# A change to a kernel

A Trainium2 kernel in raw Bass. Each change is traced through the code before it is run; then its result is given, and at the end why.

## The inputs

From the reference program:

~~~python
D_MODEL = 1024
BATCH = 1
SEQ = 1024
DEPTH = 2
CTX_LEN = 256
GRID_W = 64
HEAD_DIM = 64
A_Q_HEADS = 8
A_KV_HEADS = 2
A_GROUP = A_Q_HEADS // A_KV_HEADS
WINDOW = 128
ATTN_BLOCK = 128
ROPE_BASE = 10000.0
GLA_HEADS = 4
GLA_DK = 64
GLA_DV = 128
GLA_RANK = 16
GLA_TAU = 16.0
GLA_CHUNK = 64
A_Q_W = A_Q_HEADS * HEAD_DIM
A_KV_W = A_KV_HEADS * HEAD_DIM
GLA_K_W = GLA_HEADS * GLA_DK
GLA_V_W = GLA_HEADS * GLA_DV
EVEN_SPLITS = (A_Q_W, A_KV_W, A_KV_W, GLA_K_W, GLA_K_W, GLA_V_W, GLA_V_W, 2 * GLA_RANK)
EVEN_IN = sum(EVEN_SPLITS)
MIX_W = A_Q_W + GLA_V_W
CONV_W = 3
N_GROUPS = 4
EXPERTS_PER_GROUP = 8
N_EXPERTS = N_GROUPS * EXPERTS_PER_GROUP
TOP_K = 2
D_EXPERT = 512
MOE_BLOCK = 128
N_EVEN = (DEPTH + 1) // 2
N_ODD = DEPTH // 2
DEEPNORM_ALPHA = (2.0 * DEPTH) ** 0.25
DEEPNORM_BETA = (8.0 * DEPTH) ** -0.25
LN_EPS = 1e-5
RMS_EPS = 1e-6
kernel_name = 'hybrid_dit_swa_gla_shortconv_hmoe'
_drawn_inputs = setup_inputs
def setup_inputs(seed: int = 0) -> dict:
    key = jax.random.key(seed)
    ks = jax.random.split(key, 25)
    D = D_MODEL
    def nrm(k, shape, s):
        return jax.random.normal(k, shape, jnp.float32) * s
    return {
        'x': nrm(ks[0], (BATCH, SEQ, D), 1.0),
        'c': nrm(ks[1], (BATCH, D), 1.0),
        'ctx': nrm(ks[2], (BATCH, CTX_LEN, D), 1.0),
        'c_ctx': nrm(ks[3], (D,), 1.0),
        'w_in_even': nrm(ks[4], (N_EVEN, D, EVEN_IN), D ** -0.5),
        'w_out_even': nrm(ks[5], (N_EVEN, MIX_W, D), MIX_W ** -0.5 * DEEPNORM_BETA),
        'attn_sink': nrm(ks[6], (N_EVEN, A_Q_HEADS), 1.0),
        'gla_wa2': nrm(ks[7], (N_EVEN, 2, GLA_RANK, GLA_K_W), GLA_RANK ** -0.5),
        'gla_ba': nrm(ks[8], (N_EVEN, 2, GLA_K_W), 0.1),
        'gla_norm_w': 1.0 + nrm(ks[9], (N_EVEN, GLA_V_W), 0.02),
        'w_in_odd': nrm(ks[10], (N_ODD, D, 3 * D), D ** -0.5),
        'conv_w': nrm(ks[11], (N_ODD, CONV_W, D), CONV_W ** -0.5),
        'conv_b': nrm(ks[12], (N_ODD, D), 0.02),
        'w_out_odd': nrm(ks[13], (N_ODD, D, D), D ** -0.5 * DEEPNORM_BETA),
        'ada_w': nrm(ks[14], (DEPTH, D, 6 * D), 0.5 * D ** -0.5),
        'ada_b': nrm(ks[15], (DEPTH, 6 * D), 0.02),
        'ln_w': 1.0 + nrm(ks[16], (DEPTH, 2, D), 0.02),
        'ln_b': nrm(ks[17], (DEPTH, 2, D), 0.02),
        'router_wg': nrm(ks[18], (DEPTH, D, N_GROUPS), D ** -0.5),
        'router_bg': nrm(ks[19], (DEPTH, N_GROUPS), 0.01),
        'router_we': nrm(ks[20], (DEPTH, D, N_EXPERTS), D ** -0.5),
        'router_be': nrm(ks[21], (DEPTH, N_EXPERTS), 0.01),
        'moe_w1': nrm(ks[22], (DEPTH, N_EXPERTS, D, D_EXPERT), D ** -0.5),
        'moe_w3': nrm(ks[23], (DEPTH, N_EXPERTS, D, D_EXPERT), D ** -0.5),
        'moe_w2': nrm(ks[24], (DEPTH, N_EXPERTS, D_EXPERT, D), D_EXPERT ** -0.5 * DEEPNORM_BETA),
    }
def setup_inputs(seed=0):
    import zlib
    import numpy as np
    out = dict(_drawn_inputs(seed))
    spreads = {}
    factors = {'ctx': 7.578,
     'c_ctx': 4.34,
     'attn_sink': 64.0,
     'gla_wa2': 6.463,
     'gla_ba': 8.0,
     'gla_norm_w': 64.0,
     'conv_b': 21.867,
     'ada_b': 3.816,
     'router_bg': 58.212,
     'router_be': 56.04}
    for name, (base, spread) in spreads.items():
        noise = np.random.default_rng([zlib.crc32(name.encode()), seed]).standard_normal(out[name].shape)
        drawn = base * np.exp(spread * noise) if base else spread * noise
        out[name] = __import__('jax').numpy.asarray(drawn.astype(out[name].dtype))
    for name, factor in factors.items():
        out[name] = (out[name] * factor).astype(out[name].dtype)
    return out
~~~

## The kernel

This version passes the check below. Parts that the changes do not touch are left out, as marked.

~~~python
from contextlib import ExitStack
import numpy as np
import concourse.bass as bass
from concourse import mybir
D, SEQ, CTX, DEPTH = 1024, 1024, 256, 2
P = 128
NT, NTC = SEQ // P, (SEQ + CTX) // P
KC = D // P
EVEN_IN = 2336
Q0, K0, V0, GQ0, GK0, GV0, R0, G0 = 0, 512, 640, 768, 1024, 1280, 1792, 2304
HEADS, HD = 8, 64
GH, DV = 4, 128
NE, NG, DE = 32, 4, 512
# ... lines 14 to 53 left out
ALPHA = (2.0 * DEPTH) ** 0.25
# ... lines 55 to 104 left out
def program(nc, T, out):
    f32, i32 = mybir.dt.float32, mybir.dt.int32
    ALU, ACT, AX = mybir.AluOpType, mybir.ActivationFunctionType, mybir.AxisListType
    MUL, ADD, SUB, MAX, MIN = ALU.mult, ALU.add, ALU.subtract, ALU.max, ALU.min
    ctx = ExitStack()
    with ctx:
        sems = {}
        def S(name):
            if name not in sems:
                sems[name] = ctx.enter_context(nc.semaphore(name))
            return sems[name]
        def sb(name, shape, dt=f32):
            return ctx.enter_context(nc.sbuf_tensor(name, shape, dt))
# ... lines 118 to 125 left out
            def wait(self):
                self.eng.wait_ge(self.sem, self.n)
        bigA = sb("bigA", [P, 24576])
# ... lines 129 to 131 left out
        gate = sb("gate", [P, 2, D])
        lnwb = sb("lnwb", [P, 2 * D])
        lnw, lnb = lnwb[:, 0:D], lnwb[:, D:]
# ... lines 135 to 139 left out
        ints = sb("ints", [P, 226], i32)
        banks = [ctx.enter_context(nc.psum_tensor(f"bank{b}", [P, 1024], f32)) for b in range(4)]
        def bank(b, n=1):
            return banks[b // 2][:, (b % 2) * 512:(b % 2 + n) * 512]
        def cc(name):
            lo, hi = C_AT[name]
            return cst[:, lo:hi]
        ident = cc("ident")
        def at(big, off, *shape):
            n = int(np.prod(shape))
            v = big[:, off:off + n]
            if len(shape) == 1:
                return v
            names = "abcd"[:len(shape)]
            return v.rearrange(f"p ({' '.join(names)}) -> p {' '.join(names)}", **dict(zip(names[1:], shape[1:])))
        def wide(ap, shape):
            return ap.to_broadcast(shape)
        smoff = [0]
        def col(n):
            smoff[0] += n
            assert smoff[0] <= 512
            return small[:, smoff[0] - n:smoff[0]]
        craw = col(16).rearrange("p (s k) -> p s k", s=2)
        condx = col(16).rearrange("p (s k) -> p s k", s=2)
        modc = col(32).rearrange("p (m k s) -> p m k s", m=2, k=KC)
        modx = col(80).rearrange("p (r k) -> p r k", k=KC)
        biasc = col(96).rearrange("p (l m k) -> p l m k", l=2, k=KC)
        sink, nsink = col(8), col(8)
        nmin, rsum, rden = (col(6).rearrange("p (j g) -> p j g", j=3) for _ in range(3))
        dlx = col(16).rearrange("p (j s r c) -> p j s r c", j=2, s=2, r=2)
        ms = col(32)
        rms = col(32)
        bn6 = col(24).rearrange("p (j s) -> p j s", j=2)
# ... lines 173 to 178 stand in the diff
        gidx = ints[:, 100:102]
        sidx = ints[:, 102:104]
# ... lines 181 to 184 left out
        h_dram = [nc.dram_tensor(f"h_rows{l}", [SEQ, D], f32, kind="Internal").ap() for l in range(DEPTH)]
        y_dram = [nc.dram_tensor(f"y_rows{l}", [ROWS, D], f32, kind="Internal").ap() for l in range(DEPTH)]
        proj = at(bigA, 0, NTC, EVEN_IN)
# ... lines 188 to 200 left out
        hh = at(bigC, 0, NT, D)
# ... lines 202 to 207 left out
        prT = at(bigB, 4096, 2, 2, 640)
        unit_p = at(bigB, 6656, 2, 2, P)
# ... lines 210 to 216 stand in the diff
        w2_at = [w.rearrange("p (k n) -> p k n", k=DE // P // 2) for w in wslot]
        w13_over = [at(bigA, 4096 * n, KC, 512) for n in range(2)]
        w2_over = at(bigA, 8192, DE // P, D)
        xg = at(bigB, 0, 2, D)
        xT = at(bigB, 2048, 2, KC, P)
        yo = at(bigB, 4096, 2, D)
# ... lines 223 to 225 left out
        rbias = at(bigB, 8480, NG + NE)
# ... lines 227 to 232 left out
        zt1 = at(bigA, 16384, 2, D)
# ... lines 234 to 246 left out
        u1T = at(bigB, 0, KC, SEQ)
# ... lines 248 to 293 left out
        def mod_of(l, sub, s=0):
            if l == 0 and sub == 0:
# ... lines 296 to 301 stand in the diff
        def _(sp):
            def load(dst, src, name, **how):
                sp.dma_start(dst, src, **how).then_inc(S(name), 16)
            def x_tile(t):
                if t >= 3:
                    sp.wait_ge(S("u_T"), t - 2)
                src = T["x"][0, t * P:(t + 1) * P, :] if t < NT else T["ctx"][0, (t - NT) * P:(t - NT + 1) * P, :]
                load(xring[t % 3], src, f"x_in{t % 3}")
            load(craw[:, 0, :], T["c"].rearrange("o (p k) -> (o p) k", k=KC), "cond_in")
            load(craw[:, 1, :], T["c_ctx"].rearrange("(p k) -> p k", k=KC), "cond_in")
            ada_k = [T["ada_w"][l].rearrange("(p k) n -> p k n", k=KC) for l in range(DEPTH)]
# ... lines 313 to 343 left out
            load(cst[:, C_FIRST:], T["const_f"][:, C_FIRST:], "const_in")
            sp.wait_ge(S("wa2_zero"), 1)
            load(wa2x[0:16, 0:256], T["gla_wa2"][0, 0], "wa2_in")
            load(wa2x[16:32, 256:512], T["gla_wa2"][0, 1], "wa2_in")
            load(wa2x[32:33, :], T["gla_ba"][0].rearrange("(o d) n -> o (d n)", o=1), "wa2_in")
            load(sink, T["attn_sink"][0:1, :].to_broadcast([P, HEADS]), "wa2_in")
            for m in range(3):
                load(convp[:, m, :], T["conv_w"][0, m].rearrange("(c p) -> p c", p=P), "wa2_in",
# ... lines 352 to 357 stand in the diff
            for n in range(30, 40):
                ada_part(n)
# ... lines 360 to 362 left out
            load(normw[:, :], T["gla_norm_w"][0:1, :].to_broadcast([P, GH * DV]), "wa2_in")
            def ln_params(l, j):
                load(lnw, T["ln_w"][l, j:j + 1, :].to_broadcast([P, D]), "ln_in")
                load(lnb, T["ln_b"][l, j:j + 1, :].to_broadcast([P, D]), "ln_in")
            w_a = T["w_out_even"][0, 0:512].rearrange("(g r d) n -> g d r n", g=2, d=HD)
# ... lines 368 to 378 left out
            for t in range(NT):
                if t >= 2:
                    sp.wait_ge(S("res"), t - 1)
# ... lines 382 to 386 left out
            for l in range(DEPTH):
                for t in range(NT):
                    sp.wait_ge(S("ln"), 2 * l * NT + t + 1)
                    sp.dma_start(h_dram[l][t * P:(t + 1) * P, :], hh[:, t]).then_inc(S("h_out"), 16)
                ln_params(l, 1)
                for n, (m, h, q) in enumerate(PIECES):
# ... lines 393 to 403 left out
                    src = T[("moe_w1", "moe_w3", "moe_w2")[m]][l].rearrange("e (p h k) n -> p e h (k n)", p=P, h=2)[:, :, h]
                    if q < 2:
                        src = src[:, q, :]
                    else:
                        e = sp.value_load(order[0:1, q:q + 1], min_val=0, max_val=NE - 1)
                        src = src[:, bass.ds(e, 1), :].squeeze(1)
# ... lines 410 to 417 left out
                with sp.Fori(0, OVER // 2) as i:
                    with sp.If(2 * i < n_over):
                        for o in (2 * i, 2 * i + 1):
                            e = sp.value_load(ov[0:1, bass.ds(o, 1)], min_val=0, max_val=NE - 1)
                            for m, name in enumerate(("moe_w1", "moe_w3", "moe_w2")):
                                src = T[name][l].rearrange("e (p k) n -> p e (k n)", p=P)
# ... lines 424 to 440 left out
                if l == DEPTH - 1:
                    for t in range(NT):
                        sp.wait_ge(S("ln"), (2 * l + 1) * NT + t + 1)
                        sp.dma_start(out[0, t * P:(t + 1) * P, :], hh[:, t]).then_inc(S("out_done"), 16)
                    sp.wait_ge(S("out_done"), 16 * NT)
                    return
                sp.wait_ge(S("ln"), 2 * NT)
# ... lines 448 to 462 left out
        def _(pe):
            mm, tp = nc.tensor.matmul, nc.tensor.transpose
# ... lines 465 to 522 left out
            def side(t):
# ... lines 524 to 531 left out
                if t < NT:
                    pe.wait_ge(S("rope"), t + 1)
                    for r in range(4):
                        for g in range(2):
                            mm(bank(b)[HD * g:HD * g + HD, r * P:(r + 1) * P],
# ... lines 537 to 539 left out
                        tp(bank(b + 1)[:, (2 + r) * P:(3 + r) * P], proj[:, t, GQ0 + r * P:GQ0 + (r + 1) * P], ident)
# ... lines 541 to 547 stand in the diff
                pe.wait_ge(S("k_ev"), NTC)
                if lo:
                    pe.wait_ge(S("gate_d"), lo)
                for n in range(lo, hi):
                    mm(bank(3 + n - lo), lowT[0:33, gate_order[n], :], wa2x[:, :], start=True, stop=True)\
# ... lines 553 to 584 left out
            def probs_T(p, g):
# ... lines 586 to 592 left out
                for k, t in keys:
                    dst = bank(1)[:, P + k * P:2 * P + k * P] if k < 3 else bank(3)[:, P + (k - 3) * P:2 * P + (k - 3) * P]
# ... lines 595 to 702 left out
            for slot in range(SLOTS_ALL):
# ... lines 704 to 710 left out
                    values(slot - 3)
# ... lines 712 to 718 stand in the diff
                    pe.wait_ge(S("tile_d"), n)
                transposes(hh[:, t], 6).then_inc(S("tile_T"), 1)
            def logits(l, t):
# ... lines 722 to 737 stand in the diff
                if t >= 2:
                    pe.wait_ge(S("res"), NT + t - 1)
                for n in range(2):
# ... lines 741 to 751 stand in the diff
                    pe.wait_ge(S("mix_a"), t)
# ... lines 753 to 755 left out
            def mixed_product(t):
                def half(k0, lhs):
                    for n in range(2):
# ... lines 759 to 765 stand in the diff
                    pe.wait_ge(S("pt_a"), 2 * PAIRS)
                    pe.wait_ge(S("pt_d"), 2 * PAIRS)
                else:
                    if t >= 2:
                        pe.wait_ge(S("res"), t - 1)
                half(0, proj[:, t, 0:512].rearrange("p (k i) -> p k i", k=4))
# ... lines 772 to 774 left out
                    pe.wait_ge(S("wout_g"), 16)
# ... lines 776 to 789 stand in the diff
                rank = bank(2)[:, 0:NT * NE]
                mm(rank, cc("strict"), chosen, start=True, stop=False, skip_group_check=True)
                for t in range(NT - 1):
                    src = chosen[:, t * NE:(t + 1) * NE].unsqueeze(1)
                    mm(rank[:, (t + 1) * NE:].rearrange("p (t e) -> p t e", e=NE), cc("ones"),
                       wide(src, [P, NT - 1 - t, NE]), start=False, stop=(t == NT - 2), skip_group_check=True)
                for t in range(NT):
                    last = mm(bank(3)[:, 0:NE], cc("ones"), chosen[:, t * NE:(t + 1) * NE], start=(t == 0),
# ... lines 798 to 873 left out
            def conv_chunk(i, j):
                c = 2 * i + j
                pe.wait_ge(S(f"wc_in{j}"), 48 * (i + 1))
                for half in range(2):
                    pe.wait_ge(S("conv_a"), 2 * c + half + 1)
                    pe.wait_ge(S("conv_d"), 2 * c + half + 1)
# ... lines 880 to 884 left out
            def combined(l, t):
# ... lines 886 to 888 left out
                if t >= 2:
                    pe.wait_ge(S("nrm"), NT * (2 * l + 1) + t - 1)
                for n in range(2):
                    cols_n = slice(n * 512, (n + 1) * 512)
                    dst = bank(4 + 2 * (t % 2) + n)
                    mm(dst, alpha_i[:, :], hback[:, t % 2, cols_n], start=True, stop=False)
                    for k in range(2):
# ... lines 896 to 902 stand in the diff
                if t >= 2:
                    pe.wait_ge(S("tile_a"), n - 1)
                    pe.wait_ge(S("tile_d"), n - 1)
                transposes(hh[:, t], 2 * (t % 2)).then_inc(S("tile_T"), 1)
            moe(0)
            gate_rows(2, diag1[:, 0], 0)
# ... lines 909 to 917 stand in the diff
            with pe.Fori(0, KC // 2) as i:
                for j in range(2):
                    conv_chunk(i, j)
            pe.wait_ge(S("z_ok"), KC + 2)
# ... lines 922 to 928 stand in the diff
                combined(1, t)
        @block.scalar
        def _(act):
            A = Steps(act, "act_step")
            go = nc.scalar.activation
            def modulated(dst, b, mod, done, k0=0, k1=4):
                shift, scale = mod
                for k in range(k0, k1):
                    last = go(dst[:, k, :], bank(b + k // 4)[:, (k % 4) * P:(k % 4 + 1) * P], ACT.Identity,
                              bias=shift[:, k:k + 1], scale=scale[:, k:k + 1])
                last.then_inc(S(done), 1)
            def gate_row(n, j, b):
                act.wait_ge(S("gate_rows"), n + 1)
                dst = gate[:, j, :].rearrange("p (q k) -> p k q", k=KC)
# ... lines 943 to 946 left out
            go(condx, craw, ACT.Exp, scale=-1.0).then_inc(S("cond_a"), 1)
            act.wait_ge(S("ada_mm"), 1)
            go(mrow, bank(0), ACT.Copy).then_inc(S("cond_a"), 1)
            act.wait_ge(S("cond_ok"), 2)
            def u_tile(t):
                act.wait_ge(S("u_T"), t + 1)
                dst, mod = uT[:, :, t * P:(t + 1) * P], mod_of(0, 0, int(t >= NT))
# ... lines 954 to 958 left out
            for n, (g, t) in enumerate(units):
                if by_act(n):
                    lo, w = unit_cols(g, t)
                    act.wait_ge(S("proj_mm"), n + 1)
                    go(proj[:, t, lo:lo + w], bank(n % 3)[:, 0:w], ACT.Copy).then_inc(S("proj_a"), 1)
# ... lines 964 to 968 left out
                if 0 <= n - side_from < NT:
                    t = n - side_from
                    act.wait_ge(S("side_T"), t + 1)
                    go(proj[:, t, 0:512], bank(4 + 2 * (t % 2)), ACT.Copy).then_inc(S("q_ev"), 1)
                if n == last_unit[3]:
                    for t in range(NT):
# ... lines 975 to 977 left out
                        go(r_gate, r_gate, ACT.Silu).then_inc(S("r_silu"), 1)
                if n in lots:
# ... lines 980 to 989 left out
                    for home in homes:
                        go(home, home, ACT.Ln, bias=1.0).then_inc(S("gate_ln"), 1)
# ... lines 992 to 998 left out
            def probs_out(p, g):
# ... lines 1000 to 1003 left out
                go(prT[:, p % 2, g, lo:384], bank(1)[:, P + lo:512], ACT.Copy).then_inc(S("pt_a"), 1)
            def decays(n, lat):
# ... lines 1006 to 1017 left out
                go(exp_rest[:, :, :].rearrange("p s k -> p (s k)"), bank(6), ACT.Exp).then_inc(S("g_rest"), 1)
            for slot in range(SLOTS_ALL):
# ... lines 1020 to 1025 left out
                if 3 <= slot < PAIRS + 3 and (slot - 3) % 4 == 3:
                    n = (slot - 3) // 4
                    act.wait_ge(S("pv_mm"), slot - 2)
                    go(proj[:, n, 0:512], bank(4), ACT.Copy).then_inc(S("o_ev"), 1)
# ... lines 1030 to 1033 left out
                elif 0 <= m < NT // 2 and stage == 3:
                    act.wait_ge(S("g_o"), m + 1)
                    for u in range(2):
                        for s in range(2):
                            last = go(mixG[gla_tiles(m)[s]].rearrange("p (r u v) -> p u r v", r=2, u=2)[:, u],
                                      bank((5, 7)[u])[:, s * 256:(s + 1) * 256].rearrange("p (r v) -> p r v", r=2), ACT.Copy)
                    last.then_inc(S("g_oe_a"), 1)
                if 2 <= slot < PAIRS + 2:
# ... lines 1042 to 1053 stand in the diff
                act.wait_ge(S("route_d"), 2 * l + 2)
                go(rc8[6], rc8[5], ACT.Exp).then_inc(S("route_a"), 1)
                def rows_T(b, j):
                    act.wait_ge(S(f"x_T{l}"), b + 1)
                    modulated(xT[:, j], 2, mod_of(l, 1), f"xT_ev{l}")
                def silu(b):
                    act.wait_ge(S(f"h_mm{l}"), 4 * b + 2)
                    go(sg, bank(0), ACT.Silu).then_inc(S(f"silu_a{l}"), 1)
                def gated(b):
                    act.wait_ge(S(f"g_T{l}"), b + 1)
                    go(gT[:, 0:2, :].rearrange("p k i -> p (k i)"), bank(4)[:, 0:256], ACT.Copy).then_inc(S(f"gT_ev{l}"), 1)
                rows_T(0, 0)
                for b in range(NB):
# ... lines 1067 to 1071 left out
                    rows_T(b + 1, (b + 1) % 2)
                gated(NB - 1)
                def block_of(i, j):
# ... lines 1075 to 1077 left out
                    rows_T(b + 1, 1 - j)
                    gated(b)
# ... lines 1080 to 1115 stand in the diff
                for j in range(2):
                    c = 2 * i + j
                    for half in range(2):
                        act.wait_ge(S("conv_mm"), 2 * c + half + 1)
                        if half == 0:
                            act.wait_ge(S("z_ok"), c + 1)
# ... lines 1122 to 1131 stand in the diff
                combined(1, t)
        @block.vector
        def _(dve):
# ... lines 1135 to 1140 left out
            def modulated(dst, b, mod, done):
                shift, scale = mod
                for k in range(4, KC):
                    last = v.tensor_scalar(dst[:, k, :], bank(b + 1)[:, (k - 4) * P:(k - 3) * P],
                                           scale[:, k:k + 1], shift[:, k:k + 1], MUL, ADD)
                last.then_inc(S(done), 1)
# ... lines 1147 to 1172 left out
            for r in range(10):
                for n in range(4):
                    dve.wait_ge(S(f"ada_in{n}"), 16 * (r + 2))
                    for k in range(2 * n, 2 * n + 2):
                        part = ada_ring[n][:, k % 2, :]
# ... lines 1178 to 1196 left out
            def rotate(t):
# ... lines 1198 to 1212 left out
                v.tensor_tensor(x2, tmp[2], tmp[3], ADD).then_inc(S("rope"), 1)
# ... lines 1214 to 1238 left out
            def score_max(p, g):
# ... lines 1240 to 1244 left out
                v.tensor_tensor_reduce(out=sc[:, p % 3, g, lo:hi], in0=banks[g][:, lo:hi], in1=cc("mask")[:, lo:hi],
                                       scale=-HD ** -0.5, scalar=nsink[:, 4 * g + r:4 * g + r + 1], op0=ADD, op1=MIN,
# ... lines 1247 to 1256 left out
            def carry(n, f, b):
# ... lines 1258 to 1262 left out
                src, dst = 2 * q + f, (2 * q + 1, 2 * (1 - q))[f]
# ... lines 1264 to 1285 left out
            def gla_sum(m):
                dve.wait_ge(S("g_o"), m + 1)
                dve.wait_ge(S("g_oe_a"), NT // 2)
                for u in range(2):
                    for s in range(2):
                        dst = mixG[gla_tiles(m)[s]].rearrange("p (r u v) -> p u r v", r=2, u=2)[:, u]
                        last = v.tensor_tensor(dst, dst, bank((5, 7)[u])[:, s * 256:(s + 1) * 256]
                                               .rearrange("p (r v) -> p r v", r=2), ADD)
                last.then_inc(S("g_oe_d"), 1)
                dve.wait_ge(S("g_oe_d"), m - 3)
                for t in gla_tiles(m):
                    for h in range(GH):
                        o = mixG[t][:, h * DV:(h + 1) * DV]
                        last = v.tensor_tensor_reduce(out=gates_log[t][:, h * DV:(h + 1) * DV], in0=o, in1=o, scale=1.0, scalar=0.0, op0=MUL, op1=ADD,
# ... lines 1300 to 1306 stand in the diff
            dve.wait_ge(S("nsink"), 1)
            for slot in range(SLOTS_ALL):
# ... lines 1309 to 1337 left out
            for t in range(NT):
                for h in range(GH):
                    o = mixG[t][:, h * DV:(h + 1) * DV]
# ... lines 1341 to 1354 stand in the diff
                V(v.reciprocal(rs[:, j:j + 1], sd[:, j:j + 1]))
                V.wait()
                v.scalar_tensor_tensor(nm[:, j:j + 1], mv[:, j, 0:1], -1.0, rs[:, j:j + 1], MUL, MUL)\
# ... lines 1358 to 1370 stand in the diff
                V(v.tensor_copy(logit, bank(5)[:, 0:288].rearrange("p (t n) -> p t n", t=NT)))
                V.wait()
                lg, le = logit[:, :, 0:NG], logit[:, :, NG:]
                def first_max(x, best, rank, n, eq, key, kmax, hot):
                    w = wide(best.unsqueeze(2), [P, NT, n])
                    V(v.tensor_tensor(eq, x, w, ALU.is_equal))
                    V.wait()
                    V(v.tensor_tensor(key, eq, wide(cc(rank).unsqueeze(1), [P, NT, n]), MUL))
# ... lines 1379 to 1386 left out
                v.tensor_tensor(rs8[0], lg, wide(gmax.unsqueeze(2), [P, NT, NG]), SUB).then_inc(S("route_d"), 1)
# ... lines 1388 to 1443 left out
                v.tensor_copy(order[0:1, :], off[0:1]).then_inc(S("routed"), 1)
# ... lines 1445 to 1457 left out
                V(v.tensor_tensor_scan(incl, cc("ones")[:, 0:NE], nb, 0.0, MUL, ADD))
# ... lines 1459 to 1496 left out
                V(v.scalar_tensor_tensor(row_f[1], bank(1)[:, 0:TABLE], -1.0, row_f[0], ADD, ADD))
# ... lines 1498 to 1500 left out
                v.tensor_scalar(tok, rows_of, 1, None, ALU.arith_shift_right).then_inc(S("routed"), 1)
                V(v.tensor_tensor(rov[0:1], wide(incl[0:1, :].unsqueeze(1), [1, OVER + 1, NE]),
                                  wide(cc("iota")[0:1, 0:OVER + 1].unsqueeze(2), [1, OVER + 1, NE]), ALU.is_le))
                V.wait()
                V(red(off[0:1, 0:OVER + 1], rov[0:1], AX.X, ADD))
# ... lines 1506 to 1511 stand in the diff
                    dve.wait_ge(S(f"x_T{l}"), b + 1)
                    modulated(xT[:, j], 2, mod_of(l, 1), f"xT_ev{l}")
# ... lines 1514 to 1540 left out
                def block_of(i, j):
                    b = 2 * i + j
                    gate_up(b)
                    rows_T(b + 1, 1 - j)
# ... lines 1545 to 1550 left out
                if l == 0:
                    gate_diag(diag1[:, 0], 4 + 2)
# ... lines 1553 to 1592 stand in the diff
            V.wait()
            v.sem_inc(S("conv_d"), 2)
            v.sem_inc(S("z_ok"), 2)
            with dve.Fori(0, KC // 2) as i:
                for j in range(2):
                    c = 2 * i + j
                    for half in range(2):
                        dve.wait_ge(S("conv_a"), 2 * c + half + 3)
                        v.tensor_tensor(conv_in[:, j, 1 + half * 512:513 + half * 512], bank(3 * half + 2),
                                        conv_u[:, half], MUL).then_inc(S("conv_d"), 1)
# ... lines 1603 to 1607 left out
                    v.scalar_tensor_tensor(conv_y, conv_in[:, j, 1:SEQ + 1], par(1), conv_y, MUL, ADD).then_inc(S("taps"), 1)
                    dve.wait_ge(S("taps"), 3 * c + 2)
                    v.scalar_tensor_tensor(conv_y, conv_in[:, j, 2:SEQ + 2], par(2), conv_y, MUL, ADD).then_inc(S("taps"), 1)
# ... lines 1611 to 1622 stand in the diff
                combined(1, t)
                affine(1, t)
        @block.gpsimd
        def _(pool):
# ... lines 1627 to 1633 stand in the diff
                pool.tensor_tensor(r_gate, r_gate, normw[:, :], MUL).then_inc(S("r_norm"), 1)
# ... lines 1635 to 1671 left out
            for slot in range(SLOTS_ALL):
# ... lines 1673 to 1677 left out
                if m < 0 and stage in (0, 2):
# ... lines 1679 to 1692 stand in the diff
                def gather(j, rows):
# ... lines 1694 to 1717 left out
                def block_of(i, j):
# ... lines 1719 to 1730 left out
                    pool.wait_ge(S(f"y_over{l}"), 16 * (b + 1 - NB))
# ... lines 1732 to 1741 stand in the diff
        "conv_w", "conv_b", "w_out_odd", "ada_w", "ada_b", "ln_w", "ln_b", "router_wg", "router_bg", "router_we",
        "router_be", "moe_w1", "moe_w3", "moe_w2"]
def kernel(**inputs):
# ... lines 1745 to 1747 left out
    arrays, T = {}, {}
    tables = {"const_f": constants(), "const_i": row_numbers(), "const_t": np.full((TABLE * P, 1), ROWS, np.int32)}
    for name in _INS + list(tables):
        a = np.ascontiguousarray(inputs[name] if name in inputs else tables[name])
        arrays[f"in_{name}"] = a
        T[name] = nc.dram_tensor(f"in_{name}", a.shape, mybir.dt.from_np(a.dtype), kind="ExternalInput").ap()
# ... lines 1754 to 1757 left out
~~~

## The check

Each version is built for the chip and then run in the instruction-level simulator with its race detector on. The run must end, and the outputs must be finite and agree with the reference within bounds. A version can fail by a data race, a semaphore race, a deadlock, NaN or inf, wrong values, a read of memory that it has not written, or a refusal by the build. The simulator fills memory that was never written with NaN and refuses most reads of bytes that still belong to an earlier tile.

## Change 1, to the kernel above

~~~diff
--- before.py
+++ after.py
@@ -173,6 +173,7 @@
         mv = col(4).rearrange("p (j s) -> p j s", j=2)
         sd, rs, nm = (col(2) for _ in range(3))
         wts = col(16).rearrange("p (k t) -> p k t", k=2)
+        lncol = col(48).rearrange("p (n i k) -> p n i k", n=3, i=2)
         convp = col(32).rearrange("p (m c) -> p m c", m=4)
         epsc = col(2)
         tok, rows_of = ints[:, 0:TABLE], ints[:, TABLE:2 * TABLE]
@@ -210,7 +211,6 @@
         wout = at(bigB, 0, KC, D)
         zt0, xin = proj[:, 0:2, 768:1792], proj[:, 2:4, 768:1792]
         mixT = proj[:, 4, 768:1792].rearrange("p (j k i) -> p j k i", j=2, k=4)
-        zt = at(bigA, 10240, 2, D)
         hT = [proj[:, 8:10, 768:1792].rearrange("p j (k i) -> p j k i", k=KC), at(bigA, 22528, 2, KC, P)]
         wslot = [bigA[:, 2048 * n:2048 * (n + 1)] for n in range(12)] + [bigC[:, 2048 * n:2048 * (n + 1)] for n in range(4)]
         w13_at = [w.rearrange("p (k n) -> p k n", k=KC // 2) for w in wslot]
@@ -296,6 +296,8 @@
                 return modc[:, 0, :, s], modc[:, 1, :, s]
             r = 6 * l + 3 * sub - 2
             return modx[:, r], modx[:, r + 1]
+        def normed_mod(i):
+            return lncol[:, i, 1], lncol[:, i, 0]
         def cols(ap, n=KC):
             return ap.rearrange("p (q k) -> p k q", k=n)
         @block.sync
@@ -352,6 +354,9 @@
                      allow_slow_non_contiguous=True)
             load(convp[:, 3, :], T["conv_b"][0].rearrange("(c p) -> p c", p=P), "wa2_in",
                      allow_slow_non_contiguous=True)
+            for i, name in enumerate(("ln_w", "ln_b")):
+                load(lncol[:, 0:2, i], T[name][0].rearrange("j (p k) -> p j k", k=KC), "wa2_in")
+                load(lncol[:, 2, i], T[name][1, 0].rearrange("(p k) -> p k", k=KC), "wa2_in")
             for n in range(2 * NTC - 2, 30):
                 ada_part(n)
             w_in(2)
@@ -541,7 +546,7 @@
                 tp(bank(b + 1)[:, 0:P], proj[:, t, K0:K0 + P], ident)
                 tp(bank(b + 1)[0:32, P:2 * P], proj[:, t, G0:G0 + 32], ident).then_inc(S("side_T"), 1)
             def decay_gates(lo, hi):
-                pe.wait_ge(S("wa2_in"), 144)
+                pe.wait_ge(S("wa2_in"), 208)
                 pe.wait_ge(S("r_norm"), 1)
                 pe.wait_ge(S("sum_ev"), 20)
                 pe.wait_ge(S("q_ev"), NT)
@@ -712,7 +717,7 @@
                 if 2 <= slot < PAIRS + 2:
                     probs_T(slot - 2, 1)
             def rows_T(l, t):
-                pe.wait_ge(S("ln"), 2 * l * NT + t + 1)
+                pe.wait_ge(S("nrm"), 2 * l * NT + t + 1)
                 n = l * (2 * NT) + t
                 if t:
                     pe.wait_ge(S("tile_a"), n)
@@ -722,16 +727,15 @@
                 if t == 0:
                     pe.wait_ge(S("wr_in"), l * 64 + 64)
                 n = l * (2 * NT) + t
+                dst = bank(5)[:, t * 36:(t + 1) * 36]
+                mm(dst, cc("ones")[0:1, :], rbias[0:1, :], start=True, stop=False)
                 pe.wait_ge(S("tile_a"), n + 1)
                 pe.wait_ge(S("tile_d"), n + 1)
-                dst = bank(5)[:, t * 36:(t + 1) * 36]
-                mm(dst, cc("ones")[0:1, :], rbias[0:1, :], start=True, stop=False)
                 for k in range(KC):
                     last = mm(dst, hT[l][:, t % 2, k, :], wr[:, k, :], start=False, stop=(k == KC - 1))
                 if t == NT - 1:
                     last.then_inc(S("route_mm"), 1)
             def last_rows(l):
-                logits(l, NT - 2)
                 rows_T(l, NT - 1)
                 logits(l, NT - 1)
             def odd_product(t):
@@ -741,11 +745,11 @@
                     for k in range(KC):
                         last = mm(bank(2 * (t % 2) + n), zT[:, k, t * P:(t + 1) * P], wout1[:, k, n * 512:(n + 1) * 512],
                                   start=(k == 0), stop=(k == KC - 1))
-                    if n == 0 and t >= 2:
-                        rows_T(1, t - 2)
-                last.then_inc(S("out_mm"), 1)
-                if t >= 2:
-                    logits(1, t - 2)
+                    last.then_inc(S("out_mm"), 1)
+                    if n == 0 and t:
+                        rows_T(1, t - 1)
+                if t:
+                    logits(1, t - 1)
             def mixed_T(t):
                 pe.wait_ge(S("mix_d"), t + 1)
                 if t:
@@ -759,7 +763,8 @@
                         for k in range(4):
                             last = mm(bank(2 * (t % 2) + n), lhs[:, k, :], wout[:, k0 + k, n * 512:(n + 1) * 512],
                                       start=(k0 + k == 0), stop=(k0 + k == KC - 1), skip_group_check=True)
-                    return last
+                        if k0:
+                            last.then_inc(S("out_mm"), 1)
                 if t == 0:
                     pe.wait_ge(S("o_ev"), NT)
                     pe.wait_ge(S("wout_in"), 32)
@@ -776,14 +781,13 @@
                 if t + 1 < NT:
                     mixed_T(t + 1)
                 pe.wait_ge(S("mix_a"), t + 1)
-                if t >= 2:
-                    rows_T(0, t - 2)
-                half(4, mixT[:, t % 2]).then_inc(S("out_mm"), 1)
-                if t >= 2:
-                    logits(0, t - 2)
+                if t:
+                    rows_T(0, t - 1)
+                half(4, mixT[:, t % 2])
+                if t:
+                    logits(0, t - 1)
             for t in range(NT):
                 mixed_product(t)
-            rows_T(0, NT - 2)
             last_rows(0)
             def moe(l):
                 pe.wait_ge(S("routed"), 4 * l + 1)
@@ -896,7 +900,7 @@
                         last = mm(dst, share[:, k, t, :], pair[:, t % 2, k, cols_n], start=False, stop=(k == 1))
                 last.then_inc(S("comb"), 1)
             def stream_T(t):
-                pe.wait_ge(S("ln"), NT + t + 1)
+                pe.wait_ge(S("nrm"), NT + t + 1)
                 n = NT + t
                 if t == 0:
                     pe.wait_ge(S("gate_ev"), 4)
@@ -909,9 +913,8 @@
             gate_rows(3, diag1[:, 1], 2)
             for t in range(NT):
                 combined(0, t)
-                if t >= 2:
-                    stream_T(t - 2)
-            stream_T(NT - 2)
+                if t:
+                    stream_T(t - 1)
             stream_T(NT - 1)
             pe.wait_ge(S("tile_a"), 2 * NT)
             pe.wait_ge(S("tile_d"), 2 * NT)
@@ -922,7 +925,6 @@
             pe.wait_ge(S("wout_in"), 48)
             for t in range(NT):
                 odd_product(t)
-            rows_T(1, NT - 2)
             last_rows(1)
             moe(1)
             for t in range(NT):
@@ -1042,12 +1044,12 @@
                     probs_out(slot - 2, 1)
             act.wait_ge(S("ms_ok"), NT // 2)
             go(rms, ms, ACT.Sqrt, bias=epsc[:, 1:2], scale=1.0 / DV).then_inc(S("rms_a"), 1)
-            def ln(norm, t, z, src=None):
+            def ln(norm, t, src):
                 j, n = t % 2, NT * norm + t
                 act.wait_ge(S("var"), n + 1)
                 go(sd[:, j:j + 1], mv[:, j, 1:2], ACT.Sqrt, bias=epsc[:, 0:1]).then_inc(S("sd"), 1)
                 act.wait_ge(S("nmr"), n + 1)
-                go(z[:, j], z[:, j] if src is None else src, ACT.Identity, bias=nm[:, j:j + 1], scale=rs[:, j:j + 1]).then_inc(S("nrm"), 1)
+                go(hh[:, t], src, ACT.Identity, bias=nm[:, j:j + 1], scale=rs[:, j:j + 1]).then_inc(S("nrm"), 1)
             def moe(l):
                 act.wait_ge(S("route_d"), 2 * l + 1)
                 go(rs8[1], rs8[0], ACT.Exp).then_inc(S("route_a"), 1)
@@ -1080,36 +1082,32 @@
                 run_over(act, l, block_of)
             def router_rows(l, t):
                 act.wait_ge(S("tile_T"), 2 * NT * l + t + 1)
-                modulated(hT[l][:, t % 2], 6, mod_of(l, 1), "tile_a")
+                modulated(hT[l][:, t % 2], 6, normed_mod(2 * l), "tile_a")
             def mixed_T(t):
                 act.wait_ge(S("mix_T"), t + 1)
                 if t >= 2:
-                    act.wait_ge(S("out_mm"), t - 1)
+                    act.wait_ge(S("out_mm"), 2 * t - 2)
                 go(mixT[:, t % 2].rearrange("p k i -> p (k i)"), bank(4), ACT.Copy).then_inc(S("mix_a"), 1)
             mixed_T(0)
             for t in range(NT):
                 if t + 1 < NT:
                     mixed_T(t + 1)
-                if t >= 2:
-                    router_rows(0, t - 2)
-                ln(0, t, zt0)
-            router_rows(0, NT - 2)
+                if t:
+                    router_rows(0, t - 1)
+                ln(0, t, zt0[:, t % 2])
             router_rows(0, NT - 1)
             moe(0)
             def combined(l, t):
-                if t >= 2:
-                    act.wait_ge(S("ln"), (2 * l + 1) * NT + t - 1)
-                ln(2 * l + 1, t, zt, banks[2 + t % 2][:, :])
+                ln(2 * l + 1, t, banks[2 + t % 2][:, :])
             def stream_T(t):
                 act.wait_ge(S("tile_T"), NT + t + 1)
-                modulated(u1T[:, :, t * P:(t + 1) * P], 2 * (t % 2), mod_of(1, 0), "tile_a")
+                modulated(u1T[:, :, t * P:(t + 1) * P], 2 * (t % 2), normed_mod(1), "tile_a")
             gate_row(2, 0, 0)
             gate_row(3, 1, 2)
             for t in range(NT):
                 combined(0, t)
-                if t >= 2:
-                    stream_T(t - 2)
-            stream_T(NT - 2)
+                if t:
+                    stream_T(t - 1)
             stream_T(NT - 1)
             act.sem_inc(S("conv_a"), 2)
             with act.Fori(0, KC // 2) as i:
@@ -1122,10 +1120,9 @@
                         go(conv_u[:, half], bank(3 * half + 1), ACT.Copy)
                         go(conv_b2[:, j, half * 512:(half + 1) * 512], bank(3 * half), ACT.Copy).then_inc(S("conv_a"), 1)
             for t in range(NT):
-                if t >= 2:
-                    router_rows(1, t - 2)
-                ln(2, t, zt1)
-            router_rows(1, NT - 2)
+                if t:
+                    router_rows(1, t - 1)
+                ln(2, t, zt1[:, t % 2])
             router_rows(1, NT - 1)
             moe(1)
             for t in range(NT):
@@ -1300,7 +1297,7 @@
                                                       accum_out=ms[:, t * GH + h:t * GH + h + 1])
                 last.then_inc(S("ms_ok"), 1)
             v.tensor_scalar(alpha_i[:, :], ident, ALPHA, None, MUL)
-            dve.wait_ge(S("wa2_in"), 144)
+            dve.wait_ge(S("wa2_in"), 208)
             v.tensor_scalar(nsink, sink, -1.0, None, MUL).then_inc(S("nsink"), 1)
             dve.wait_ge(S("proj_a"), n_act)
             dve.wait_ge(S("proj_d"), n_dve)
@@ -1341,14 +1338,21 @@
                     last = v.scalar_tensor_tensor(o, o, rms[:, t * GH + h:t * GH + h + 1],
                                                   proj[:, t, R0 + h * DV:R0 + (h + 1) * DV], MUL, MUL)
                 last.then_inc(S("mix_d"), 1)
-            def ln_stats(norm, t, z):
-                j = t % 2
+            for i, (l, sub) in enumerate(((0, 1), (1, 0), (1, 1))):
+                shift, scale = mod_of(l, sub)
+                V(v.tensor_tensor(lncol[:, i], lncol[:, i], wide(scale.unsqueeze(1), [P, 2, KC]), MUL))
+                V.wait()
+                V(v.tensor_tensor(lncol[:, i, 1], lncol[:, i, 1], shift, ADD))
+            V.wait()
+            def half_stats(z, n):
+                last = v.bn_stats(bn6[:, 0, 6 * n:6 * n + 6], z[:, n * 512:(n + 1) * 512])
+                if n:
+                    V(last)
+            def ln_stats(norm, t):
                 if t >= 2:
                     dve.wait_ge(S("nrm"), NT * norm + t - 1)
-                v.bn_stats(bn6[:, 0, 0:6], z[:, 0:512])
-                V(v.bn_stats(bn6[:, 0, 6:12], z[:, 512:1024]))
-                V.wait()
-                v.bn_aggr(mv[:, j, :], bn6[:, 0, :]).then_inc(S("var"), 1)
+                V.wait()
+                v.bn_aggr(mv[:, t % 2, :], bn6[:, 0, :]).then_inc(S("var"), 1)
             def ln_scale(norm, t):
                 j = t % 2
                 dve.wait_ge(S("sd"), NT * norm + t + 1)
@@ -1358,13 +1362,21 @@
                     .then_inc(S("nmr"), 1)
             def residual(l, t, z, x):
                 j = t % 2
-                dve.wait_ge(S("out_mm"), l * NT + t + 1)
                 if t >= 2:
-                    dve.wait_ge(S("ln"), 2 * l * NT + t - 1)
-                V(v.tensor_tensor(z[:, j], banks[j][:, :], gate[:, 0, :], MUL))
-                V.wait()
-                v.scalar_tensor_tensor(z[:, j], x, ALPHA, z[:, j], MUL, ADD).then_inc(S("res"), 1)
-                dve.wait_ge(S("res"), l * NT + t + 1)
+                    dve.wait_ge(S("nrm"), 2 * l * NT + t - 1)
+                for n in range(2):
+                    part = slice(n * 512, (n + 1) * 512)
+                    dve.wait_ge(S("out_mm"), 2 * (l * NT + t) + n + 1)
+                    V(v.tensor_tensor(z[:, j, part], bank(2 * j + n), gate[:, 0, part], MUL))
+                    V.wait()
+                    last = v.scalar_tensor_tensor(z[:, j, part], x[:, part], ALPHA, z[:, j, part], MUL, ADD)
+                    if n == 0:
+                        V(last)
+                        V.wait()
+                    else:
+                        last.then_inc(S("res"), 1)
+                        dve.wait_ge(S("res"), l * NT + t + 1)
+                    half_stats(z[:, j], n)
             def moe(l):
                 red = v.tensor_reduce
                 dve.wait_ge(S("route_mm"), 3 * l + 1)
@@ -1506,6 +1518,7 @@
                 V.wait()
                 V(v.tensor_scalar(off[0:1, 0:OVER + 1], off[0:1, 0:OVER + 1], float(NE - 1), None, MIN))
                 V.wait()
+                dve.wait_ge(S("ln"), 2 * l * NT + 1)
                 v.tensor_copy(ov[0:1, 0:OVER + 1], off[0:1, 0:OVER + 1])
                 v.tensor_copy(ov[0:1, OVER + 1:OVER + 2], incl[0:1, NE - 1:NE]).then_inc(S("routed"), 1)
                 def rows_T(b, j):
@@ -1553,40 +1566,40 @@
                     gate_diag(diag1[:, 1], 4 + 5)
             def combined(l, t):
                 dve.wait_ge(S("comb"), l * NT + t + 1)
-                ln_stats(2 * l + 1, t, banks[2 + t % 2])
+                for n in range(2):
+                    half_stats(banks[2 + t % 2], n)
+                ln_stats(2 * l + 1, t)
                 ln_scale(2 * l + 1, t)
             def affine(l, t):
-                j, n = t % 2, NT * (2 * l + 1) + t
                 if t == 0:
                     dve.wait_ge(S("ln_in"), 32 * (2 * l + 2))
-                dve.wait_ge(S("nrm"), n + 1)
-                V(v.tensor_tensor(zt[:, j], zt[:, j], lnw, MUL))
-                V.wait()
-                v.tensor_tensor(hh[:, t], zt[:, j], lnb, ADD).then_inc(S("ln"), 1)
+                dve.wait_ge(S("nrm"), NT * (2 * l + 1) + t + 1)
+                V(v.tensor_tensor(hh[:, t], hh[:, t], lnw, MUL))
+                V.wait()
+                v.tensor_tensor(hh[:, t], hh[:, t], lnb, ADD).then_inc(S("ln"), 1)
             def router_rows(l, t):
                 dve.wait_ge(S("tile_T"), 2 * NT * l + t + 1)
-                modulated(hT[l][:, t % 2], 6, mod_of(l, 1), "tile_d")
+                modulated(hT[l][:, t % 2], 6, normed_mod(2 * l), "tile_d")
             for t in range(NT):
-                if t >= 2:
-                    router_rows(0, t - 2)
+                if t:
+                    router_rows(0, t - 1)
                 dve.wait_ge(S(f"x_in{t % 2}"), 16 * (t // 2 + 5 - t % 2))
                 residual(0, t, zt0, xin[:, t % 2])
-                ln_stats(0, t, zt0[:, t % 2])
+                ln_stats(0, t)
                 ln_scale(0, t)
-            router_rows(0, NT - 2)
             router_rows(0, NT - 1)
             moe(0)
             def stream_T(t):
                 dve.wait_ge(S("tile_T"), NT + t + 1)
-                modulated(u1T[:, :, t * P:(t + 1) * P], 2 * (t % 2), mod_of(1, 0), "tile_d")
+                modulated(u1T[:, :, t * P:(t + 1) * P], 2 * (t % 2), normed_mod(1), "tile_d")
             for t in range(NT):
                 combined(0, t)
-                if t >= 2:
-                    stream_T(t - 2)
+                if t:
+                    stream_T(t - 1)
+            stream_T(NT - 1)
+            for t in range(NT):
                 affine(0, t)
-            stream_T(NT - 2)
-            stream_T(NT - 1)
-            dve.wait_ge(S("wa2_in"), 144)
+            dve.wait_ge(S("wa2_in"), 208)
             for j in range(2):
                 v.memset(conv_in[:, j, 0:1], 0.0)
                 V(v.memset(conv_in[:, j, SEQ + 1:SEQ + 2], 0.0))
@@ -1611,12 +1624,11 @@
                     dve.wait_ge(S("taps"), 3 * c + 3)
                     v.scalar_tensor_tensor(zT[:, c, :], conv_y, par(3), conv_b2[:, j], ADD, MUL).then_inc(S("z_ok"), 1)
             for t in range(NT):
-                if t >= 2:
-                    router_rows(1, t - 2)
+                if t:
+                    router_rows(1, t - 1)
                 residual(1, t, zt1, hh[:, t])
-                ln_stats(2, t, zt1[:, t % 2])
+                ln_stats(2, t)
                 ln_scale(2, t)
-            router_rows(1, NT - 2)
             router_rows(1, NT - 1)
             moe(1)
             for t in range(NT):
@@ -1627,7 +1639,7 @@
             G = Steps(pool, "pool_step")
             pool.memset(lowT[32:33, :, :], 1.0).then_inc(S("r_norm"), 1)
             pool.wait_ge(S("r_norm"), 1)
-            pool.wait_ge(S("wa2_in"), 144)
+            pool.wait_ge(S("wa2_in"), 208)
             for t in range(NT):
                 pool.wait_ge(S("r_silu"), t + 1)
                 r_gate = proj[:, t, R0:R0 + 512]
@@ -1679,14 +1691,13 @@
                     store(stage // 2, ctx_tiles[stage // 2], slot)
                 elif m >= 0 and stage == 0:
                     store(m + 2, gla_tiles(m), slot)
-            def ln(l, k, t, z):
-                j, n = t % 2, NT * (2 * l + k) + t
+            def ln(l, t):
                 if t == 0:
-                    pool.wait_ge(S("ln_in"), 32 * (2 * l + k + 1))
-                pool.wait_ge(S("nrm"), n + 1)
-                G(pool.tensor_tensor(z[:, j], z[:, j], lnw, MUL))
+                    pool.wait_ge(S("ln_in"), 32 * (2 * l + 1))
+                pool.wait_ge(S("tile_T"), 2 * NT * l + t + 1)
+                G(pool.tensor_tensor(hh[:, t], hh[:, t], lnw, MUL))
                 G.wait()
-                pool.tensor_tensor(hh[:, t], z[:, j], lnb, ADD).then_inc(S("ln"), 1)
+                pool.tensor_tensor(hh[:, t], hh[:, t], lnb, ADD).then_inc(S("ln"), 1)
             def moe(l):
                 pool.wait_ge(S("routed"), 4 * l + 3)
                 pool.wait_ge(S("h_out"), l * 16 * NT + 16 * NT)
@@ -1732,10 +1743,10 @@
                     pool.sem_inc(S(f"over_step{l}"), 1)
                 run_over(pool, l, block_of)
             for t in range(NT):
-                ln(0, 0, t, zt0)
+                ln(0, t)
             moe(0)
             for t in range(NT):
-                ln(1, 0, t, zt1)
+                ln(1, t)
             moe(1)
 GLA_SCALE = 64 ** -0.5
 _INS = ["x", "c", "ctx", "c_ctx", "w_in_even", "w_out_even", "attn_sink", "gla_wa2", "gla_ba", "gla_norm_w", "w_in_odd",
~~~

### Trace

1. Hunks in order.
- `lncol = col(48)`: three norms × (weight, bias) × 8 columns. `zt` (bigA 10240) goes. `normed_mod(i)` is added.
- SP: four loads on `wa2_in`. The thresholds 144 become 208 on PE, DVE (twice) and Pool.
- PE: `rows_T` and `stream_T` wait `nrm` instead of `ln`. The bias matmul of `logits` (bank 5) moves ahead of the `tile_a`/`tile_d` waits. `out_mm` counts two per tile. The lag drops from two tiles to one.
- ACT: `ln` writes `hh[:, t]`. The modulations use `normed_mod`. `mixed_T` waits `2 * t - 2`. `combined` loses its `ln` wait.
- DVE: computes `lncol`, runs the residual and `bn_stats` by halves, moves layer 0's `affine` after all `stream_T`, and adds an `ln` wait before `ov`.
- Pool: `ln` works in place on `hh` after `tile_T`.

2. Space in `small`. Printed columns: 16+16+32+80+96 = 240, sink pair 16, the three of 6 give 18, dlx 16, ms 32, rms 32, bn6 24 → 378. Then mv 4, sd/rs/nm 6, wts 16 → 404, lncol 48 → 452, convp 32, epsc 2 → 486. The assertion allows 512. Whether left-out lines call `col` again is not visible; 26 columns remain.

3. `wa2_in`. Old loads: wa2x 3, sink 1, conv_w 3, conv_b 1, normw 1 = 9 → 144. The new loop adds 2 × 2 = 4, so 13 × 16 = 208. All printed waits ask the full total, so no partial count is relied on. Shapes: `ln_w[0]` "j (p k) -> p j k" is [128,2,8], and `lncol[:, 0:2, i]` is [128,2,8], with the last dimension contiguous.

4. Algebra. h = n·w + b and the modulation is h·scale + shift, giving n·(w·scale) + (b·scale + shift). DVE first multiplies both rows by `scale`, waits, then adds `shift` to row 1. `normed_mod` returns (row 1, row 0), matching `shift, scale = mod`. Index 0 holds ln[0,0] with mod (0,1), index 1 holds ln[0,1] with (1,0), index 2 holds ln[1,0] with (1,1). Users: `normed_mod(2 * l)` → 0, 2 and stream → 1. Is the column order d = 8p + k right? `cols` uses "p (q k) -> p k q" and the condition loads use "(p k)", the same order.

5. Does ACT read `lncol` before DVE writes it? DVE ends that block with `V.wait()` and only later raises `var` and `nmr`. ACT's first `router_rows` follows `ln(0, 0)`, which waits `nmr`. The loads are covered on DVE by `wa2_in` 208. The `modx` writers are left out.

6. `out_mm` by hand, layer 0. `half(0, ..)` has k0 = 0, so no increment; `half(4, ..)` increments after n = 0 and n = 1. Tile 0 gives 1, 2; tile 7 gives 15, 16. DVE waits 2t+n+1: 1, 2, ..., 16. Layer 1 waits 17 for tile 0 half 0, and `odd_product(0)` makes 17, 18. ACT `mixed_T(2)` waits 2: tile 0 finished both halves, so `mixT[:, 0]` is free. `mixed_T(7)` waits 12: tiles 0..5 done. Any SP wait on this semaphore in left-out lines cannot be judged.

7. Banks in the halved residual. DVE reads bank 2j while PE writes bank 2j+1. The Trainium skill's PSUM page forbids two engines in the same bank × quadrant at once; these are different banks. PE returns to bank 2j at tile t+2 after `res` ≥ t+1, and `res` rises only after half 1; half 0's reads precede a `V.wait()`. Transposes use banks 6 and 7, logits 5, mixT 4.

8. The early bias matmul. Does its start in bank 5 clear a live group? PE has closed logits t-1, and nothing else goes into bank 5 before this tile's eight matmuls. Old readers: DVE's `gla_sum` precedes `mix_d`; ACT's `g_oe_a` was waited by DVE; in layer 1 DVE's conv reads precede `z_ok`, which PE waits. `wr_in` is waited above it at t = 0. Finished groups keep their data, since a start clears bits only.

9. Deadlock with lag one, layer 0. PE t=0: half(0), mixed_T(0), mixed_T(1), half(4), out_mm 2. DVE: residual(0), var. ACT: mixed_T(0), mixed_T(1), ln(0) → nrm 1. PE t=1: `rows_T(0, 0)` waits nrm 1, then tile_T 1, half(4), logits waits tile_a 1/tile_d 1. ACT t=1: mixed_T(2) waits PE's mixed_T(2), which is issued in PE's t=2, unless logits(0) blocks PE first.

10. That point needs an index check. In PE t=1 the call is `mixed_T(t + 1)` = mixed_T(2), issued before rows_T(0,0). ACT t=1 also calls mixed_T(2), needing out_mm 2, already there. ACT then does router_rows(0,0) with tile_T 1 and raises tile_a 1. Step 9's last sentence is wrong; PE proceeds. Middle t=4: ACT mixed_T(5) needs mix_T 6 and out_mm 8 (tiles 0..3), then router_rows(3). t=7: rows 6, then `last_rows` does row 7. All eight logits occur.

11. Layer 1: `odd_product(t)` at n = 0 calls rows_T(1,t-1), needing nrm 16+t, from ACT `ln(2, t-1)`, whose tile already has both out_mm counts. For t=1, tile_T 17; ACT and DVE wait 2·8·1+0+1 = 17. `hT[t%2]`: tile_T of row t comes after logits t-1 on PE, later than logits t-2 that read the buffer.

12. `hh` ownership. ACT writes `hh[:, t]`, PE reads it after nrm, Pool writes after tile_T, then SP stores after `ln`. In layer 1 DVE reads `hh[:, t]` as x before `res`, var and nmr, and ACT overwrites after nmr. MoE weight slots 12..15 alias `hh` (bigC 0:8192): SP's `ln` 8 now also implies PE's row reads; PE's slot reads precede `comb`, hence ACT's later write. `zt0` reuse: nrm t-1 at t=2 is 1, ACT's read of slot 0. Layer 1: 17.

13. The moved `affine`. PE `stream_T(t)` no longer needs `ln`; at t=0 nrm 9. Its bank wait at t=2 is tile_a 9, the count after stream tile 0. DVE finishes `stream_T(7)` (tile_T 16) before in-place affine, so PE has read all of `hh`. `ln` reaches 16 afterwards, SP then loads conv weights and the next ln pair; PE waits the conv weights. No printed wait on `ln` 9..15 stands on that path; the SP lines feeding `hback` are left out.
DVE's later read of `hh` is ordered through SP, `wc_in`, PE and `conv_a`.

14. Lost Pool-to-DVE waits. DVE formerly waited `ln` in `residual`, which proved Pool had left `moe(0)` before `ov` is rewritten. `dve.wait_ge(S("ln"), 2 * l * NT + 1)` asks 17 in layer 1, raised by Pool's first layer-1 tile after its `ln_in` 96. Besides `ln_in` 96 Pool needs tile_T 17, so no cycle. `ln` increments alternate Pool, DVE, Pool, DVE, with `ln_in` 96 behind `ln` 16 and comb behind Pool's work.

15. Statistics. `bn6` half 0 of the next tile follows `bn_aggr`, whose `var` was answered by `sd`. The second `bn_stats` carries V and `V.wait()` precedes `bn_aggr`. `mv[t%2]` waits nrm.

16. Weighing: no fault is found. The riskiest new access is Pool's in-place rewrite of `hh` while PE transposes it, closed by `pool.wait_ge(S("tile_T"), 2 * NT * l + t + 1)`; next is `ov`, closed by the new `ln` wait. Remaining doubt sits in unprinted SP waits and `col` calls. The forecast is a pass.

Verdict before the run: it passes the check (chance of passing: 80 in 100).

### Result

The version passed the check. It also gave the right result on a Trainium2 chip.

## Why change 1 passed

A near version failed with a data race:

~~~text
RaceCondition: Single-core race (core 0)
WRITE(ints) without proper synchronization with prior op READ(ints) which is Pool_sequencer instruction #379, but this WRITE is only synchronized with Pool_sequencer instructions through #377.
Prior Instruction I-19509 :  PL TensorLoad wait:S[routed]>=4 out=[R[Pool_tmp_load_ints_19508]] in=[dt.int32@ints_set+129:[[226, 1], [1, 1]]] 
Current Instruction I-18428 : DVE TensorCopy out=[dt.int32@ints_set+129:[[226, 1], [1, 1]]] in=[dt.float32@bigB_set+6591:[[10240, 1], [1, 1]]]  update:S[routed]++1
~~~

From that version to this one:

~~~diff
--- before.py
+++ after.py
@@ -1519,4 +1519,5 @@
                 V(v.tensor_scalar(off[0:1, 0:OVER + 1], off[0:1, 0:OVER + 1], float(NE - 1), None, MIN))
                 V.wait()
+                dve.wait_ge(S("ln"), 2 * l * NT + 1)
                 v.tensor_copy(ov[0:1, 0:OVER + 1], off[0:1, 0:OVER + 1])
                 v.tensor_copy(ov[0:1, OVER + 1:OVER + 2], incl[0:1, NE - 1:NE]).then_inc(S("routed"), 1)
~~~

`ov` is one buffer in `ints`, rewritten in each layer. The last copy, `v.tensor_copy(ov[0:1, OVER + 1:OVER + 2], incl[0:1, NE - 1:NE])`, writes the overflow count, which Pool's sequencer also loads.

The change removes `dve.wait_ge(S("ln"), 2 * l * NT + t - 1)` from `residual`. With t = 2 and l = 1 that asked for 17. Pool raises 17 in `ln(1, 0)`, which stands after `moe(0)` in its program, so the old wait also proved that Pool's layer 0 loads were over. The replacement on `nrm` is raised by ACT and does not cover Pool's last load.

`dve.wait_ge(S("ln"), 2 * l * NT + 1)` asks for 17 again, just before `ov` is written. Eight increments from Pool and eight from DVE make 16, so 17 needs Pool's first layer 1 tile.

The near version lacks only this line. Its message names the pair: a Pool `TensorLoad` behind `S[routed]>=4`, and a one-element DVE `TensorCopy` on the same `ints` cell, at 129, with `S[routed]++1`. Four `routed` counts per layer make the load layer 0's; the write is therefore likely layer 1's. DVE was ordered only through Pool #377, while the load is #379. The rule, a write must be ordered after every earlier read, comes from the message.

The trace in hindsight. The forecast was right. Step 14 decided it: it names the wait removed from `residual`, the reuse of `ov` and the value 17 from Pool's first layer 1 tile, all of which recount correctly. Step 9 is false: "waits PE's mixed_T(2), which is issued in PE's t=2". PE calls `mixed_T(t + 1)`, so it is issued at t = 1, as step 10 corrects. The simulator's pass settles the `small` space in step 2 and shows no hang or race from the unprinted SP waits of steps 6 and 13. Steps 5, 12 and 13 rested partly on left-out lines: the `modx` writers, the slot loads, the conv loads and `hback`. The chip run gave the right result; that does not prove every ordering there.

To carry over. When a change removes or retargets a semaphore wait, list every engine whose earlier work that wait also proved finished, including sequencer loads of a table reused in the next layer. Then find the wait that now orders each rewrite after those reads.
